# A change to a kernel

A Trainium2 kernel in Tile. Each change is traced through the code before it is run; then its result is given, and at the end why.

## The inputs

From the reference program:

~~~python
D_MODEL = 1024
BATCH = 1
SEQ = 2048
DEPTH = 2
GRID_W = 64
CTX_LEN = 256
N_EVEN = (DEPTH + 1) // 2
N_ODD = DEPTH // 2
NORM_EPS = 1e-6
SSD_WIDTH = D_MODEL
SSD_HEAD_DIM = 64
SSD_HEADS = SSD_WIDTH // SSD_HEAD_DIM
SSD_GROUPS = 4
SSD_STATE = 128
SSD_CONV = 5
SSD_CHUNK = 128
CONV_CH = SSD_WIDTH + 2 * SSD_GROUPS * SSD_STATE
S5_WIDTH = D_MODEL // 2
S5_GROUP = 16
S5_GROUPS = S5_WIDTH // S5_GROUP
S5_STATE = 64
DT_MIN = 1e-3
DT_MAX = 1e-1
EVEN_CUTS = [SSD_WIDTH, SSD_WIDTH + CONV_CH, SSD_WIDTH + CONV_CH + 2 * SSD_HEADS,
             SSD_WIDTH + CONV_CH + 2 * SSD_HEADS + S5_WIDTH]
EVEN_IN = EVEN_CUTS[-1] + S5_WIDTH
EVEN_OUT = SSD_WIDTH + S5_WIDTH
ATTN_HEAD_DIM = 64
ATTN_Q_HEADS = D_MODEL // ATTN_HEAD_DIM
ATTN_KV_HEADS = 4
ATTN_Q_BLOCK = 128
Q_W = ATTN_Q_HEADS * ATTN_HEAD_DIM
KV_W = ATTN_KV_HEADS * ATTN_HEAD_DIM
ODD_CUTS = [Q_W, Q_W + KV_W, Q_W + 2 * KV_W]
ODD_IN = 2 * Q_W + 2 * KV_W
ROPE_PAIRS = ATTN_HEAD_DIM // 4
ROPE_THETA = 10000.0
~~~

The reference program's inputs, by name, type and shape:

~~~text
x: float32 [1, 2048, 1024]
c: float32 [1, 1024]
ctx: float32 [1, 256, 1024]
c_ctx: float32 [1024]
ada_w: float32 [2, 1024, 3072]
ada_b: float32 [2, 3072]
ev_w_in: float32 [1, 1024, 4128]
ev_conv_w: float32 [1, 2048, 5]
ev_conv_b: float32 [1, 2048]
ev_dt_bias: float32 [1, 2, 16]
ev_a_log: float32 [1, 2, 16]
ev_d_ssd: float32 [1, 16]
ev_ssd_norm: float32 [1, 1024]
ev_lam_re: float32 [1, 2, 32, 64]
ev_lam_im: float32 [1, 2, 32, 64]
ev_log_step: float32 [1, 2, 32]
ev_b_re: float32 [1, 32, 64, 16]
ev_b_im: float32 [1, 32, 64, 16]
ev_c_re: float32 [1, 2, 32, 16, 64]
ev_c_im: float32 [1, 2, 32, 16, 64]
ev_d_s5: float32 [1, 512]
ev_glu_w: float32 [1, 512, 512]
ev_glu_b: float32 [1, 512]
ev_w_out: float32 [1, 1536, 1024]
od_w_in: float32 [1, 1024, 2560]
od_q_gain: float32 [1, 64]
od_k_gain: float32 [1, 64]
od_w_out: float32 [1, 1024, 1024]
final_gain: float32 [1024]
~~~

## The kernel

This version passes the check below. Parts that the changes do not touch are left out, as marked.

~~~python
import math
from contextlib import ExitStack
import concourse.bass as bass
import concourse.tile as tile
from concourse import mybir
from concourse._compat import with_exitstack
from concourse.masks import make_identity
F32 = mybir.dt.float32
F32R = mybir.dt.float32r
F16 = mybir.dt.float16
BF16 = mybir.dt.bfloat16
AF = mybir.ActivationFunctionType
# ... lines 13 to 25 left out
        self.ctx, self.tc, self.nc, self.I, self.S = ctx, tc, tc.nc, I, S
# ... lines 27 to 46 left out
def modulation(E, parts, width, pool, wps, bufs=2, psbufs=1, ahead=None, bank=None):
    nc, I, S = E.nc, E.I, E.S
# ... lines 49 to 92 left out
    nc, I, S, tc = E.nc, E.I, E.S, E.tc
# ... lines 94 to 275 left out
    nc, I, S = E.nc, E.I, E.S
# ... lines 277 to 403 left out
def ssd(E, keep, slots):
    nc, I, S, tc = E.nc, E.I, E.S, E.tc
# ... lines 406 to 408 left out
    with ExitStack() as outer:
# ... lines 410 to 677 left out
        with ExitStack() as ctx:
# ... lines 679 to 686 left out
            NH = 2 * NCH
# ... lines 688 to 768 left out
            for h in range(NH + 1):
                c, j = divmod(h, 2)
                live = h < NH
# ... lines 772 to 785 left out
                if live and j == 0 and c + 1 < NCH:
# ... lines 787 to 808 left out
                if live:
# ... lines 810 to 872 left out
    nc, I, S, tc = E.nc, E.I, E.S, E.tc
# ... lines 874 to 948 left out
    nc, I, S, tc = E.nc, E.I, E.S, E.tc
# ... lines 950 to 1242 left out
    nc, I, S, tc = E.nc, E.I, E.S, E.tc
# ... lines 1244 to 1635 left out
def odd_attention(E, out):
    nc, I, S, tc = E.nc, E.I, E.S, E.tc
    v, gp = nc.vector, nc.gpsimd
    with ExitStack() as ctx:
        kp = ctx.enter_context(tc.tile_pool(name="at_k", bufs=2, side="right", reuse_waits="tile"))
        sp = ctx.enter_context(tc.tile_pool(name="at_l", bufs=2, reuse_waits="tile"))
# ... lines 1642 to 1677 left out
                gp.tensor_tensor(out=vv[:, :, 65:129], in0=x, in1=vv[:, :, 0:64], op=ALU.subtract)
            else:
                v.scalar_tensor_tensor(out=vv[:, :, 65:129], in0=x, scalar=E.vscale[:, 0:1], in1=vv[:, :, 0:64],
                                       op0=ALU.mult, op1=ALU.subtract)
        OW = {}
        def out_weights(u, b):
            n = u - 1
            k, half = divmod(n, 2)
            if b == 0 and half == 1 and 0 <= k + 1 < KC:
                OW[k + 1] = sp.tile([P, DM], F32, tag=("oh", "ol")[k % 2], name="wr", bufs=1)
                nc.sync.dma_start(out=OW[k + 1], in_=I["od_wo"][:, k + 1])
            if b == 0 and n == 0:
                for w in ("wh", "wl"):
                    W[w] = (wp if w == "wh" else vp).tile([P, KC, DM], F32R, tag=w, name=w)
            if b == 2 and 0 < n <= 2 * KC:
                kk, h = divmod(n - 1, 2)
                cs = slice(h * 512, h * 512 + 512)
                split_raw(nc, v, W["wh"][:, kk, cs], W["wl"][:, kk, cs], OW[kk][:, cs])
            if b == 2 and 0 <= n < 2 * KC:
                cs = slice(half * 512, half * 512 + 512)
                gp.tensor_tensor(out=OW[k][:, cs], in0=OW[k][:, cs], in1=gate[:, cs], op=ALU.mult)
        QT = [None] * 16
        UN = {}
        todo, small = {}, []
        def unit(u):
            return u // 16, (u // 4) % 4, u % 4
        def s_step(u, b):
            qt, kv, hh = unit(u)
            if b == 0:
                if hh == 0 and u // 4 + 1 < 64:
                    load_q(u // 4 + 1)
                UN[u] = dict(mx=kp.tile([P, 8], F32, tag="mx", name="mx", bufs=4), st=[None] * NTH)
            U, Q = UN[u], QB[u // 4]
            st = U["st"][b] = pp.tile([P, TH], F32, tag=f"st{b}", name="st", bufs=2)
            mx = U["mx"]
            ps = sps.tile([P, 1024], F32, tag="s", name="s", bufs=2)
            for c0, n in ((0, 512), (512, TH - 512)):
                for i in range(2):
                    nc.tensor.matmul(ps[:, c0:c0 + n], Q[:, hh % 2, i, hh // 2], KS[kv][:, b * TH + c0:b * TH + c0 + n],
                                     start=(i == 0), stop=(i == 1))
            v.tensor_tensor_reduce(out=st, in0=ps[:, :TH], in1=zero.to_broadcast([P, TH]), scale=1.0,
                                   scalar=NEG if b == 0 else mx[:, b - 1:b], op0=ALU.add, op1=ALU.max,
                                   accum_out=mx[:, b:b + 1])
            if b == NTH - 1:
                v.tensor_scalar(out=mx[:, 6:7], in0=mx[:, b:b + 1], scalar1=-1.0, scalar2=LOGP, op0=ALU.mult, op1=ALU.add)
        def exp_step(u, b):
            st = UN[u]["st"][b]
            nc.scalar.activation(out=st, in_=st, func=AF.Exp, bias=UN[u]["mx"][:, 6:7])
        def n_step(u, b):
            n = DCH[b] * P
            nat = UN[u]["nat", b] = pp.tile([P, 2, n], F16, tag=f"nat{b}", name="nat", bufs=2)
            p = UN[u]["st"][b][:, :n]
            gp.tensor_scalar(out=nat[:, 0], in0=p, scalar1=1.0, scalar2=0.0, op0=ALU.mult, op1=ALU.add)
            gp.tensor_tensor(out=nat[:, 1], in0=p, in1=nat[:, 0], op=ALU.subtract)
        def d_step(u, b):
            T = UN[u]["T", b] = pp.tile([P, 2 * DCH[b], P], F16, tag=f"T{b}", name="T", bufs=2)
            nc.sync.dma_start_transpose(out=T, in_=UN[u]["nat", b].rearrange("p a c -> p (a c)"))
        def t_step(u):
            pt = UN[u]["pt"] = tps.tile([P, TCH, P], F32, tag="tp", name="tp")
            for j, c in enumerate(range(DCH[0] + DCH[1], NS)):
                b, k = divmod(c, TH // P)
                nc.tensor.transpose(pt[:, j], UN[u]["st"][b][:, k * P:(k + 1) * P], E.ident)
        def split_step(u):
            hi, lo = [pp.tile([P, TCH, P], F16, tag=n, name=n, bufs=2) for n in ("hi", "lo")]
            pt = UN[u]["pt"]
            nc.scalar.activation(out=hi, in_=pt, func=AF.Copy)
            UN[u]["hl"] = hi, lo
        def lower_step(u):
            hi, lo = UN[u]["hl"]
            v.tensor_tensor(out=lo, in0=UN[u]["pt"], in1=hi, op=ALU.subtract)
        def pv_step(u, g):
            qt, kv, hh = unit(u)
            if g == 0:
                UN[u]["pv"] = sps.tile([P, 130], F32, tag="pv", name="pv", bufs=1)
            pv = UN[u]["pv"]
            c0, n = ((0, DCH[0]), (DCH[0], DCH[1]), (DCH[0] + DCH[1], TCH))[g]
            for k in range(n):
                c = c0 + k
                if g < 2:
                    hi, lo = [UN[u]["T", g][:, i * n + k, :] for i in range(2)]
# ... lines 1758 to 1764 stand in the diff
                    else:
                        nc.tensor.matmul(pv[:, 0:65], lo, V2[:, c, kv, 0:65], start=False, stop=False)
        def pv_end(u):
            qt, kv, hh = unit(u)
            pv = UN[u]["pv"]
            if u % 16 == 3:
                QT[qt] = sp.tile([P, DM], F32, tag="o", name="o", bufs=1)
            if u % 16 == 0:
                SG[qt] = sp.tile([P, DM], F32, tag="sg", name="sg", bufs=1)
                nc.sync.dma_start(out=SG[qt], in_=S["sg"][qt * P:(qt + 1) * P, :])
            if hh == 0:
                QR[kv % 2] = sp.tile([P, 4, 130], F32, tag="r", name="r")
            R = QR[kv % 2]
            nc.scalar.activation(out=R[:, hh, 0:129], in_=pv[:, 0:129], func=AF.Copy)
            if hh == 3:
                oc = QT[qt][:, kv * 256:(kv + 1) * 256].rearrange("p (h d) -> p h d", d=HD)
                rs = sp.tile([P, 4, 1], F32, tag="rs", name="rs")
                v.reciprocal(rs, R[:, :, 64:65])
                of = QT[qt][:, kv * 256:(kv + 1) * 256]
                sgk = SG[qt][:, kv * 256:(kv + 1) * 256]
                small.extend([
                    lambda: gp.tensor_tensor(out=oc, in0=R[:, :, 0:64], in1=R[:, :, 65:129], op=ALU.add),
                    lambda: gp.tensor_tensor(out=oc, in0=oc, in1=rs.to_broadcast([P, 4, HD]), op=ALU.mult),
                    lambda: gp.tensor_tensor(out=of, in0=of, in1=sgk, op=ALU.mult)])
            del UN[u]
            if u % 16 == 15:
                finish(qt, u + 1)
        def finish(qt, w):
            qc = slice(qt * P, (qt + 1) * P)
            o = QT[qt]
            F = {}
            def tr(q):
                if q == 0:
                    F["oh"] = sp.tile([P, KC, P], F32R, tag="oh", name="oh", bufs=1)
                    F["ol"] = sp.tile([P, KC, P], F32R, tag="ol", name="ol", bufs=1)
                pt = sps.tile([P, 512], F32, tag="po", name="pt", bufs=1)
                for k in range(4):
                    kk = 4 * q + k
                    nc.tensor.transpose(pt[:, k * P:(k + 1) * P], o[:, kk * P:(kk + 1) * P], E.ident)
                ks = slice(4 * q, 4 * q + 4)
                p4 = pt.rearrange("p (k t) -> p k t", t=P)
                nc.scalar.activation(out=F["oh"][:, ks], in_=p4, func=AF.Copy)
                sub_lo(v, F["ol"][:, ks], p4, F["oh"][:, ks])
            def mm(c, k):
                cs = slice(c * 512, (c + 1) * 512)
                if c == 0 and k == KC // 2:
                    F["h"] = sp.tile([P, DM], F32, tag="h", name="h", bufs=1)
                    nc.sync.dma_start(out=F["h"], in_=S["h"][NCTX + qt * P:NCTX + (qt + 1) * P, :])
                if k == 0:
                    F["po"] = sps.tile([P, 512], F32, tag="po", name="po", bufs=1)
                po, oh, ol = F["po"], F["oh"], F["ol"]
                wh, wl = W["wh"][:, k, cs], W["wl"][:, k, cs]
                nc.tensor.matmul(po, oh[:, k], wh, start=(k == 0), stop=False)
                nc.tensor.matmul(po, oh[:, k], wl, start=False, stop=False)
                nc.tensor.matmul(po, ol[:, k], wh, start=False, stop=(k == KC - 1))
                if k == KC - 1:
                    v.tensor_tensor(out=F["h"][:, cs], in0=po, in1=F["h"][:, cs], op=ALU.add)
            def norm():
                F["r"] = rms_rstd(E, sp, F["h"].rearrange("p (k c) -> p k c", c=P), DM, "fr", F["oh"])
            def end(c):
                h, cs = F["h"], slice(c * 512, (c + 1) * 512)
                nc.scalar.activation(out=h[:, cs], in_=h[:, cs], func=AF.Copy, scale=F["r"])
                v.tensor_tensor(out=h[:, cs], in0=h[:, cs], in1=fg[:, cs], op=ALU.mult)
# ... lines 1828 to 1834 stand in the diff
        NU = 256
        load_keys(0)
        load_values()
        todo[-1, 0] = [lambda: load_keys(1)]
        todo[-1, 1] = [lambda: nc.sync.dma_start(out=gate, in_=S["gate"][1, 0:1].broadcast_to([P, DM]))]
        todo[0, 2] = [lambda: gp.tensor_scalar(out=gate, in0=gate, scalar1=E.vscale[:, 1:2], scalar2=0.0,
                                               op0=ALU.mult, op1=ALU.add)]
        todo[1, 1] = [lambda: load_keys(2)]
        todo[2, 1] = [lambda: nc.sync.dma_start(out=fg, in_=I["final_gain"].broadcast_to([P, DM]))]
        todo[4, 1] = [lambda: load_keys(3)]
        for i in range(-2 * NTH, (NU + 2) * NTH):
            u, b = divmod(i, NTH)
            if 0 <= i + VSTEP < NS // 3:
                values(i + VSTEP)
            out_weights(u, b)
            live = lambda w: 0 <= w < NU
            if live(u + 2):
# ... lines 1852 to 1868 stand in the diff
                lower_step(u)
            if small:
                small.pop(0)()
            for f in todo.pop((u, b), []):
                f()
        for k in sorted(todo):
            for f in todo[k]:
                f()
SCRATCH = {
    "aT": (KC, P, T), "uT": (512, T), "un": (T, 512), "xn": (T, 1024), "bn": (T, 512),
    "bT": (512, T), "cT": (512, T), "dtT": (32, T),
    "gate": (2, 2, DM), "acs": (2, NCH, 16, P), "y": (T, 1024), "sb": (NCH, P, 1024), "s5o": (512, T),
    "ssdr": (P, 4, 2 * NCH * 16), "E": (NG, 16, ESZ), "s5r": (P, sum(w for _, w in S5R)), "y5": (T, 512), "h": (T, 1024),
    "q": (16, NKV, P, 2, 2, P), "kh": (256, T), "kl": (256, T), "v": (T, 256), "sg": (2048, 1024),
}
@with_exitstack
def tile_hybrid(ctx, tc, I, out, phases=None, preload=None, dumps=None):
    nc = tc.nc
    on = lambda p: phases is None or p in phases
    dpool = ctx.enter_context(tc.tile_pool(name="scratch", bufs=1, space=DRAM, reuse_waits="tile"))
    S = {k: dpool.tile(list(s), F32, tag=k, name=k) for k, s in SCRATCH.items()}
    for k, ap in (preload or {}).items():
        nc.sync.dma_start(out=S[k], in_=ap)
    E = Env(ctx, tc, I, S)
    const = ctx.enter_context(tc.tile_pool(name="const", bufs=1, reuse_waits="tile"))
    E.const = const
    E.ident = const.tile([P, P], F32, tag="ident", name="ident")
    make_identity(nc, E.ident)
    E.mhalf = const.tile([P, 1], F32, tag="mhalf", name="mhalf")
    nc.gpsimd.memset(E.mhalf, -0.5)
    E.vscale = const.tile([P, 2], F32, tag="vscale", name="vscale")
    E.sc = const.tile([P, KC, 2], F32, tag="sc", name="sc")
    E.col0 = const.tile([P, 2, KC, 2], F32, tag="col0", name="col0")
    E.col1 = const.tile([P, 2, KC, 2], F32, tag="col1", name="col1")
    nc.sync.dma_start(out=E.sc, in_=I["cc"])
    nc.scalar.activation(out=E.sc, in_=E.sc, func=AF.Silu)
    with ExitStack() as start:
        steps = []
        if on("M"):
            mp = start.enter_context(tc.tile_pool(name="mod_s", bufs=2, reuse_waits="tile"))
            mps = start.enter_context(tc.tile_pool(name="mod_p", bufs=2, space=PSUM, reuse_waits="tile"))
        parameters = s5_parameters(E) if on("S") else iter(())
        next(parameters, None)
        if on("M"):
            steps = modulation(E, [(0, 0, 2 * DM, E.col0)], 512, mp, mps, 4, 2, 2)
        next(parameters, None)
        for f in steps:
            f()
        for _ in parameters:
            pass
    early = ctx.enter_context(ExitStack())
    with tc.tile_pool(name="dts", bufs=1, side="right", reuse_waits="tile") as dts:
        finish = lambda: None
        if on("A"):
            finish = even_projections(E, dts.tile([P, 512], F32, tag="dt", name="dt"))
        slots = Slots(early.enter_context(tc.tile_pool(name="slots", bufs=1, reuse_waits="tile")))
        if on("S"):
            s5(E, finish, slots)
        else:
            finish()
    if on("N") and not on("S"):
        with tc.tile_pool(name="mod_s", bufs=2, reuse_waits="tile") as mp, tc.tile_pool(name="mod_p", bufs=2, space=PSUM, reuse_waits="tile") as mps:
            for f in late_modulation(E, mp, mps):
                f()
    if on("B") and not on("S"):
        with tc.tile_pool(name="pr_s", bufs=1, reuse_waits="tile") as mp, tc.tile_pool(name="pr_p", bufs=2, space=PSUM, reuse_waits="tile") as mps:
            for _ in ssd_prepare(E, mp, lambda: mps.tile([P, 288], F32, tag="pv", name="prep")):
                pass
    with ExitStack() as keep:
        last = ssd(E, keep, slots) if on("B") else [lambda: None] * 3
        early.close()
        if on("C"):
            even_output_odd_projections(E, last, keep)
        else:
            for f in last:
                f()
    if on("F"):
        odd_attention(E, out)
    for k, ap in (dumps or {}).items():
        nc.sync.dma_start(out=ap, in_=S[k])
# ... lines 1949 to 2002 left out
    arrays, I = {}, {}
    for name, a in _prep(inputs).items():
        arrays[f"in_{name}_dram"] = a
        I[name] = nc.dram_tensor(f"in_{name}_dram", a.shape, mybir.dt.from_np(a.dtype), kind="ExternalInput").ap()
# ... lines 2007 to 2011 left out
~~~

## The check

Each version is built for the chip and then run in the instruction-level simulator with its race detector on. The run must end, and the outputs must be finite and agree with the reference within bounds. A version can fail by a data race, a semaphore race, a deadlock, NaN or inf, wrong values, a read of memory that it has not written, or a refusal by the build. The simulator fills memory that was never written with NaN and refuses most reads of bytes that still belong to an earlier tile. Tile gives a tile its slot at its first write; tiles of one tag take their slots in the order in which the code first writes them, while other ready work may be reordered; a deadlock over slots is found when the kernel is built. The race detector takes semaphore waits and drains, with what follows from them, as order. Queue order serves between TensorE's matmuls and transposes, except in the row-tile case below; on another engine it does not order a compute instruction's write after an earlier compute instruction's read, whatever the distance. It also counts as data races, when nothing orders them, two engines on one PSUM bank and 32-partition quadrant, reads included; two matmuls from different row tiles of one tiling mode into one bank and quadrant; and two Pool instructions in which different Q7 cores both read or both write the same 16 partitions, the cores being counted from each operand's start partition. A wait on an engine's compute instruction covers its earlier compute instructions. Most reads of SBUF or PSUM bytes last written under another tensor's name are refused, padding included.

## Change 1, to the kernel above

~~~diff
--- before.py
+++ after.py
@@ -1758,7 +1758,7 @@
                 else:
                     hi, lo = [t[:, k] for t in UN[u]["hl"]]
                 first = g == 0 and k == 0
-                end = g == 2 and k == n - 1
+                end = g == 1 and k == n - 1
                 for w in (0, 1) if first else (1, 0) if k == n - 1 else (0, 1):
                     if w == 0:
                         nc.tensor.matmul(pv[:, 0:129], hi, V2[:, c, kv, 0:129], start=first, stop=end)
@@ -1828,7 +1828,7 @@
             def store():
                 nc.sync.dma_start(out=out[qc, :], in_=F["h"])
             products = [lambda c=c, k=k: mm(c, k) for c in range(2) for k in range(KC)]
-            at = [(w + 1, 2), (w + 2, 2)] + [(w + j, 2) for j in range(3, 17)] + [(w + 6, 1), (w + 12, 1)]
+            at = [(w + 1, 1), (w + 2, 1)] + [(w + j, 1) for j in range(3, 17)] + [(w + 6, 2), (w + 12, 2)]
             at = sorted(at) + [(w + 17, 1), (w + 18, 1), (w + 19, 1), (w + 20, 1)]
             for k, f in zip(at, [lambda: tr(0), lambda: tr(1)] + products + [norm, lambda: end(0), lambda: end(1), store]):
                 todo.setdefault(k, []).append(f)
@@ -1852,17 +1852,17 @@
                 s_step(u + 2, b)
             if b == 1 and live(u):
                 split_step(u)
-            if b == 2 and live(u - 1):
+            if b == 1 and live(u - 1):
                 pv_end(u - 1)
             if live(u + 1):
                 exp_step(u + 1, b)
                 if b < NTH - 1:
                     n_step(u + 1, b)
+            if b == 0 and live(u - 1):
+                for g in (0, 2, 1):
+                    pv_step(u - 1, g)
             if b == 0 and live(u):
                 t_step(u)
-            if live(u - 1):
-                for g in ((0,), (1, 2), ())[b]:
-                    pv_step(u - 1, g)
             if live(u + 1) and b < NTH - 1:
                 d_step(u + 1, b)
             if b == 1 and live(u):
~~~

### Trace

1. Hunks.
   - 1: `end` moves from g == 2 to g == 1 (PSUM tag `pv`, bufs=1).
   - 2: `at` swaps b=2 and b=1, so the transposes and most products move one step earlier (tags `oh`, `ol`, `po`, `h`).
   - 3: `pv_end(u-1)` moves from b=2 to b=1. All of `pv_step(u-1, g)` moves to b=0, in order 0, 2, 1, before `t_step(u)` (tags `T*`, `hi`, `lo`, `tp`, `r`, `o`, `sg`).

2. Accumulation flags. `first = g == 0 and k == 0` still marks the first matmul issued, columns 0:129. Group 1 is now last; at k == n-1 the order `(1, 0)` issues the lo matmul, then the hi one with `stop=end`. One start and one stop per unit, at the two ends of the issue order. The Trainium skill says that matmuls start and complete in program order, so reordering the groups only reorders the sum. Closed.

3. Are the operands of `pv_step(u-1)` at (u,0) written earlier in the code? T(u-1,0) and T(u-1,1) come from `d_step(u + 1, b)` at (u-2,0) and (u-2,1). `hl` comes from `split_step` and `lower_step` at (u-1,1). For unit 0, T is written at u=-1, `hl` at (0,1), and the read is at (1,0). All precede.

4. Slots. T has bufs=2: T(u+1,0) takes the slot of T(u-1,0) at (u,0), and `d_step` stands after the moved `pv_step`. `hi`/`lo` of u take the slot of u-2, last read at (u-1,0). `tp` of u follows `lower_step(u-1)`. `pv` of u-1 at (u,0) follows `pv_end(u-2)` at (u-1,1). No later use of `UN[u-1]` survives `del UN[u]`: the remaining calls at (u,1) and (u,2) name u, u+1 or u+2. Closed.

5. Does V2 hold every chunk at the first full read? `values(i + VSTEP)` runs for indices 0 to 5 and is called near the top of each trip. Unit 0 formerly read groups 1 and 2 at i=4; now it reads them at (1,0), i=3. `values(5)` is called at i = 5 - VSTEP, so VSTEP >= 2 is needed where VSTEP >= 1 sufficed. VSTEP and most of the body of `values` stand in omitted lines. The printed lines show no fault, but this stays open.

6. Deferred work. `pv_end(w-1)` runs at (w,1) and pushes three lambdas; they pop at (w,1), (w,2) and (w+1,0). `tr(0)` at (w+1,1) reads `o` after them, as it must. `sg` reloads in `pv_end(w)` at (w+1,1), after its last reader at (w+1,0). `o` of the next block is first written no earlier than (w+4,1), after `tr(1)` at (w+2,1).

7. `at` count: 2 + 14 + 2 = 18, for two `tr` and 16 products; the sort puts (w+6,1) before (w+6,2). Product c=0,k=4 still falls at (w+6,2), after the previous store at (w+4,1). The last product is at (w+16,1). At (w+17,1) `norm` and the next block's `tr(0)` now share a key; `norm` was appended by the earlier `finish`, so it uses the old `oh` first.

8. Tag `oh` against `out_weights`. OW[7] is made with k=6, tag "oh", at (14,0). Its last read is `split_raw` for n=16, kk=7, h=1, at (17,2). For block 0, w=16, and `tr(0)` now stands at (17,1), formerly (17,2) after `out_weights`. So the code writes F["oh"] before the last read of OW[7], with bufs=1. Is that a cycle? F["oh"] must wait for OW[7]'s release, which needs the (17,2) `split_raw`. That call takes OW[7], scaled at (16,2), and writes `W["wh"]` and `W["wl"]`; its printed operands include neither `oh`, `ol` nor `po`. Other ready work may be scheduled ahead of the blocked copy, so the release can happen. OW[6], tag "ol", is last read at (15,2). The first product, at (19,1), follows both. The wait is resolvable; no cycle shows.

9. Tail. `pv_step(255)` runs at (256,0) and `pv_end(255)` at (256,1). Its lambdas pop by (257,0), `tr(0)` pops at (257,1), and later keys drain in `sorted(todo)` order. Closed.

10. PSUM and legality. No new engine touches PSUM; `pv` is still written by TensorE and read by ScalarE, and `gp` still sees SBUF only. Pool sizes are unchanged.

11. Forecast. The riskiest access is the `oh` write ahead of OW[7]'s last read. It closes because `split_raw(nc, v, W["wh"][:, kk, cs], W["wl"][:, kk, cs], OW[kk][:, cs])` needs nothing from `tr`. A slot deadlock there ranks next, then an early V2 read if VSTEP is 1. Passing is the likelier outcome.

Verdict before the run: it passes the check (chance of passing: 60 in 100).

### Result

The version deadlocked.

~~~text
DeadlockException: Deadlock detected!
Tile oh_22708 (needed by I-22715, InstActivation from kernel.py::1806) is waiting for a slot of tag 'oh' (without tag= or offset=, a tile's tag is its name) of pool 'at_l' (bufs=1); all of that tag's slots are held by wr_22347.
If the tiles on a line above must be live at the same time, raise bufs= for their tag or give some of them another tag.
  line 2008, in kernel: with _tile.TileContext(nc) as tc:
~~~

## Trying a fix

`oh_22708` is `F["oh"]`, first written in `tr(0)` by the activation at line 1806. The tag's only slot is held by `wr_22347`, which by the counts is `OW[7]`: `k` = 6 in `out_weights` gives it tag "oh". Its last reader is `split_raw` with n = 16, kk = 7, h = 1, at (17,2). For the first block w = 16, so `(w + 1, 1)` in `at` writes the new tile at (17,1), one trip before that read. Step 8 found this order but trusted reordering to free the slot; the build did not get there, likely because of engine use in the left-out `split_raw`. The repair can put `tr(0)` after that read. Its own key does so without moving products; bufs=2 would cost space. `(w + 2, 1)` already follows.

~~~diff
--- before.py
+++ after.py
@@ -1829,5 +1829,5 @@
                 nc.sync.dma_start(out=out[qc, :], in_=F["h"])
             products = [lambda c=c, k=k: mm(c, k) for c in range(2) for k in range(KC)]
-            at = [(w + 1, 1), (w + 2, 1)] + [(w + j, 1) for j in range(3, 17)] + [(w + 6, 2), (w + 12, 2)]
+            at = [(w + 1, 2), (w + 2, 1)] + [(w + j, 1) for j in range(3, 17)] + [(w + 6, 2), (w + 12, 2)]
             at = sorted(at) + [(w + 17, 1), (w + 18, 1), (w + 19, 1), (w + 20, 1)]
             for k, f in zip(at, [lambda: tr(0), lambda: tr(1)] + products + [norm, lambda: end(0), lambda: end(1), store]):
~~~

At (17,2) `out_weights` runs before the `todo` entries, so `OW[7]` is last read before `tr(0)` writes "oh". The sorted keys stay distinct and number 18; `tr(1)` at (w+2,1) and the first product at (w+3,1) keep their order, with one "po" slot each time. No tile grows. A fault hidden by the deadlock remains possible: the earlier V2 read of step 5, if VSTEP is 1. That is the main weight against passing. Chance of passing: 84 in 100.

The patched version passed the check.

The run confirms that placing `tr(0)` at `(w + 1, 2)` removes the deadlock and that the rest of change 1 passes, though the patched version was not run on a chip. The patch cures the fault for the check. It gives up the earlier `tr(0)` in all 16 blocks, while only the first meets `out_weights`. The remark on engine use in `split_raw` guesses at left-out lines, and the pass does not test it.

## Why change 1 failed

The rule that makes the new tile wait is the check's slot rule: a tile gets its slot at its first write, and tiles of one tag are first written in the order of the code. With `bufs=1`, the later tile waits for the earlier one's release, which needs all of its readers.

Before the change, both uses fell in one trip, and `out_weights(u, b)` stood ahead of `todo.pop((u, b), [])`. That placement was the protection. Which dependency kept the later read from being ordered first is not shown.

On a chip. The build stops while the instructions are being ordered, so no program exists and nothing reaches a chip.

The trace in hindsight. Step 8 found the pair and its trips, then closed the suspicion on "Other ready work may be scheduled ahead of the blocked copy, so the release can happen." That permission was taken as a guarantee, and the conclusion drawn from it, "The wait is resolvable; no cycle shows.", is what the build refuted. Step 11 repeated the error when it said that this access "closes" because `split_raw` needs nothing from `tr`.

Step 8 judged `split_raw` by its printed operands alone, although the call is also handed `nc` and so may issue on more than the vector engine. It named no line that places the old tile's last read before the new tile's first write. It had itself noted that `tr(0)` formerly stood after `out_weights` in trip (17,2). The loss of that order was visible before any run and should have outweighed an argument from possible reordering.

Step 5's open question falls away: the patched version keeps the moved `pv_step` and passed.

To carry over. When a change moves the first write of a tile earlier, or the last use of an earlier tile of its tag later, find the earlier tile whose slot it needs, whatever that tile's name (with `bufs=1`, the one written before it under the tag), and check that the earlier tile's last use stands ahead of the new first write in the code. Where it does not, the build may still order the work, but that has to be shown. A later read that the scheduler might hoist does not close the question.
